# A change to a kernel

A Trainium2 kernel in Tile for eight cores. Each change is traced through the code before it is run; then its result is given, and at the end why.

## The inputs

From the reference program:

~~~python
D_MODEL = 2048
BATCH = 1
SEQ = 256
DEPTH = 1
CHUNK = 64
Q_BLOCK = 128
ROPE_THETA = 10000.0
EPS = 1e-6
DA_HEADS = 8
DA_HEAD_DIM = 128
DA_V_DIM = 2 * DA_HEAD_DIM
DA_QK_WIDTH = DA_HEADS * 2 * DA_HEAD_DIM
DA_WIDTH = DA_HEADS * DA_V_DIM
RW_HEAD_DIM = 64
RW_HEADS = D_MODEL // RW_HEAD_DIM
RW_WIDTH = RW_HEADS * RW_HEAD_DIM
RW_DECAY_RANK = max(32, int(round(math.sqrt(D_MODEL) * 1.8 / 32)) * 32)
RW_AAA_RANK = max(32, int(round(math.sqrt(D_MODEL) * 1.8 / 32)) * 32)
RW_GATE_RANK = max(32, int(round(0.6 * D_MODEL ** 0.8 / 32)) * 32)
RW_GN_EPS = 1e-5 * RW_HEAD_DIM
RW_TOTAL = 3 * RW_WIDTH + RW_DECAY_RANK + RW_AAA_RANK + RW_GATE_RANK
D_FF = -(-8 * D_MODEL // (3 * 256)) * 256
OFF_DA_Q = 0
OFF_DA_K = OFF_DA_Q + DA_QK_WIDTH
OFF_DA_V = OFF_DA_K + DA_QK_WIDTH
OFF_RW = OFF_DA_V + DA_WIDTH
OFF_GATE = OFF_RW + RW_TOTAL
N_IN = OFF_GATE + 2 * D_MODEL
kernel_name = "hybrid_diffattn_rwkv7_gated_block"
~~~

The reference program's inputs, by name, type and shape, before any split over the cores:

~~~text
x: bfloat16 [1, 256, 2048]
w_in: bfloat16 [1, 2048, 16832]
b_gate: bfloat16 [1, 4096]
g_mix_pre: bfloat16 [1, 2048]
g_mix_post: bfloat16 [1, 2048]
g_ffn_pre: bfloat16 [1, 2048]
g_ffn_post: bfloat16 [1, 2048]
da_lambda_q: bfloat16 [1, 2, 128]
da_lambda_k: bfloat16 [1, 2, 128]
da_subln_g: bfloat16 [1, 256]
rw_mu: bfloat16 [1, 6592]
rw_w0: bfloat16 [1, 2048]
rw_w_up: bfloat16 [1, 96, 2048]
rw_a0: bfloat16 [1, 2048]
rw_a_up: bfloat16 [1, 96, 2048]
rw_g_up: bfloat16 [1, 256, 2048]
rw_k_k: bfloat16 [1, 2048]
rw_k_a: bfloat16 [1, 2048]
rw_r_k: bfloat16 [1, 32, 64]
rw_ln_w: bfloat16 [1, 2048]
rw_ln_b: bfloat16 [1, 2048]
w_branch_a: bfloat16 [1, 2048, 2048]
w_branch_b: bfloat16 [1, 2048, 2048]
w_out: bfloat16 [1, 2048, 2048]
w_ffn_in: bfloat16 [1, 2048, 11264]
w_ffn_out: bfloat16 [1, 5632, 2048]
~~~

## The kernel

This version passes the check below. Parts that the changes do not touch are left out, as marked.

~~~python
import math
import numpy as np
import ml_dtypes
import concourse.bass as bass
from concourse import mybir
from contextlib import ExitStack
ACT = mybir.ActivationFunctionType
ALU = mybir.AluOpType
AX = mybir.AxisListType
BF = mybir.dt.bfloat16
F32 = mybir.dt.float32
ALL8 = ("core_a", "core_b", "hbm")
# ... lines 13 to 22 left out
def _consts():
    i = np.arange(128)
    same = (i[:, None] // 64) == (i[None, :] // 64)
    eye = np.eye(128)
# ... lines 27 to 49 left out
def kernel(tc, ins, outs):
    nc = tc.nc
    V, S, G, PE, SY = nc.vector, nc.scalar, nc.gpsimd, nc.tensor, nc.sync
    out = outs[0]
    mm = PE.matmul
    P = 128
    with tc.sbuf_pool(name="cst", bufs=1) as cp, \
         tc.sbuf_pool(name="wts", bufs=1) as wp, \
         tc.sbuf_pool(name="act", bufs=1) as ap, \
         tc.psum_pool(name="pacc", bufs=3) as pacc, \
         tc.psum_pool(name="prw", bufs=3) as prw, \
         tc.psum_pool(name="pat", bufs=2) as pat:
        def acc_tile(name):
            return pacc.tile([P, 2, 256], F32, name=name, tag="acc")
        def rw_tile(name, shape=(P, 512), dt=F32):
            return prw.tile(list(shape), dt, name=name, tag="rw")
        def at_tile(name, shape=(P, 512), dt=F32):
            return pat.tile(list(shape), dt, name=name, tag="at")
        ph1 = ExitStack()
        ph2 = ExitStack()
        p1a = ph1.enter_context(tc.sbuf_pool(name="ph1a", bufs=1))
        p1 = ph1.enter_context(tc.sbuf_pool(name="ph1", bufs=1))
# ... lines 72 to 79 stand in the diff
        cst_d = nc.inline_tensor(data, name="cst_tab")
        cst = cp.tile([P, data.shape[1]], BF, name="cst")
        def C(n):
            o, w = offs[n]
# ... lines 84 to 101 stand in the diff
        pid = SY.partition_id()
        W = ins["w_in"][0].rearrange("(k p) c -> p k c", p=P)
        wlow = ap.tile([P, 16, 128], BF, name="wlow", tag="wl")
        SY.dma_start(out=wlow[:], in_=W[:, :, bass.ds(pid * 56 + 12288, 128)])
        def load_w_dyn(name, off, pieces=2):
            t = wtile(name)
            n = 16 // pieces
            for i in range(pieces):
                SY.dma_start(out=t[:, i * n:(i + 1) * n, :],
                             in_=W[:, i * n:(i + 1) * n, bass.ds(pid * 256 + off, 256)])
# ... lines 112 to 121 stand in the diff
        vrow(56, ins["rw_a0"][0], 2)
        vrow(58, ins["rw_k_k"][0], 2)
        vrow(60, ins["rw_k_a"][0], 2)
        vrow(62, ins["rw_r_k"][0].rearrange("h d -> (h d)"), 2)
        vrow(64, ins["rw_ln_w"][0], 2)
        vrow(66, ins["rw_ln_b"][0], 2)
        vrow(75, ins["da_subln_g"][0], 2)
        vrow(16, ins["g_mix_post"][0], 16)
        vrow(32, ins["g_ffn_pre"][0], 16)
        wr = load_w_dyn("wr", 6144)
        SY.dma_start(out=cst[:, 128:], in_=cst_d[:, 128:])
        wv = load_w_dyn("wv", 10240)
        wu, au, gu = ins["rw_w_up"][0], ins["rw_a_up"][0], ins["rw_g_up"][0]
# ... lines 135 to 149 left out
        for T in range(2):
# ... lines 151 to 164 left out
        wov = ins["w_out"][0].rearrange("(k p) c -> p k c", p=P)
        for i in range(2):
            SY.dma_start(out=wo[:, :, i * 1024:(i + 1) * 1024], in_=wov[:, :, i * 1024:(i + 1) * 1024])
        FI = ins["w_ffn_in"][0].rearrange("(k p) c -> p k c", p=P)
        wfi = []
        for i in range(2):
            pair = []
            for gu_ in range(2):
                t = wtile(f"wf{i}{gu_}")
                for h in range(2):
                    SY.dma_start(out=t[:, h * 8:h * 8 + 8, :],
                                 in_=FI[:, h * 8:h * 8 + 8, bass.ds(pid * 704 + 5632 * gu_ + i * 256, 256)])
# ... lines 177 to 197 stand in the diff
                s = cc.sems[sem_i[0]]
# ... lines 199 to 205 stand in the diff
            V.tensor_copy(gmT[:], gps_[:])
            pT = cp.tile([P, 128], F32, name="pT")
            def pv(j):
                return pT[:, j:j + 1]
# ... lines 210 to 258 stand in the diff
                G.memset(pb[:, 1:2], 0.0)
# ... lines 260 to 289 stand in the diff
                S.activation(thw[:, f * 256:(f + 1) * 256], zw[:, f, :], ACT.Tanh, scale=0.5, bias=dv(8 + f))
# ... lines 291 to 304 stand in the diff
            L = p1a.tile([P, 512], F32, name="L", tag="L")
# ... lines 306 to 374 stand in the diff
            vps = rw_tile("vps", (P, 4, 128))
            for T in range(2):
# ... lines 377 to 405 stand in the diff
            mask_bd = C("bd").unsqueeze(1).broadcast_to([P, 2, 128])
            ABK = p1.tile([P, 8, 4, 128], BF, name="ABK", tag="big")
            ABs, AKs, ABr, AKr = ([ABK[:, 2 * j + T] for T in range(2)] for j in range(4))
            Wc = p1.tile([P, 2, 4, 64], BF, name="Wc", tag="Gp")
            Uu = p1.tile([P, 2, 4, 64], BF, name="Uu", tag="Bh")
            Uz, Wz = [None, None], [None, None]
            def amat(dst, Xz, T, part, mask):
                ps = rw_tile("amps", (P, 4, 128))
                for f in range(2):
# ... lines 415 to 421 stand in the diff
                for f in range(2):
                    for p in range(2):
                        mm(ps[:, f * 2 + p, :], AR[:, f * 2 + T, 0, :],
                           Bz[:, p, f * 256 + T * 128:f * 256 + T * 128 + 128], start=True, stop=True)
                XX = tp.tile([P, 4, 128], BF, name=f"XX{T}")
                V.tensor_tensor(XX[:], ps[:], mask_lo, ALU.mult)
                amat(AKs[T], Kz, T, 0, mask_us)
                Z = tp.tile([P, 4, 128], BF, name=f"Z{T}")
                ps = rw_tile("avps", (P, 4, 64))
                for f in range(2):
                    for p in range(2):
                        mm(ps[:, f * 2 + p, :], AKs[T][:, f * 2 + p, :], Vu[:, T, f, p * 64:p * 64 + 64], start=True, stop=True)
                S.copy(Z[:, :, 64:128], ps[:])
                G.tensor_copy(Z[:, :, 0:64], KAt[:, T].rearrange("p b c d -> p (b c) d"))
                XT = ABs[T]
                yield
                for lev in range(6):
                    if lev < 5:
                        xtp = rw_tile("xtp", (P, 4, 128))
                        for h in range(4):
                            mm(xtp[:, h, :], XX[:, h, :], XT[:, h, :], start=True, stop=True)
                        nxt = tp.tile([P, 4, 128], BF, name=f"XT{T}")
                        S.copy(nxt[:], xtp[:])
                        if lev < 4:
                            xp = rw_tile("xp", (P, 4, 128))
# ... lines 447 to 456 stand in the diff
                    if lev < 5:
                        zn = tp.tile([P, 4, 128], BF, name=f"Z{T}")
                        V.tensor_tensor(zn[:], zps[:], Z[:], ALU.add)
                        Z, XT = zn, nxt
                        if lev < 4:
                            XX = nx
                    else:
                        V.tensor_tensor(Wc[:, T], zps[:, :, 0:64], Z[:, :, 0:64], ALU.add)
                        V.tensor_tensor(Uu[:, T], zps[:, :, 64:128], Z[:, :, 64:128], ALU.add)
                    yield
# ... lines 467 to 490 stand in the diff
                for f in range(2):
                    proj(a[:, f, :], w, f * 128)
                if i == 0:
                    cr = p1.tile([P, 256], BF, name="cr")
                    sr = p1.tile([P, 256], BF, name="sr")
                    V.tensor_tensor(cr[:], C("cos"), rbc[:], ALU.mult)
                    V.tensor_tensor(sr[:], C("sin"), rbc[:], ALU.mult)
                ro = p1.tile([P, 2, 256], BF, name=f"ro{i}")
                ra = tp.tile([P, 2, 256], BF, name="ra", bufs=1)
                rb = tp.tile([P, 2, 256], BF, name="rb")
                qb = tp.tile([P, 2, 256], BF, name="qb", bufs=1)
                S.copy(qb[:], a[:])
                V.tensor_tensor(ra[:], qb[:], cr[:].unsqueeze(1).broadcast_to([P, 2, 256]), ALU.mult)
                G.tensor_tensor(rb[0:64], qb[64:128], sr[64:128].unsqueeze(1).broadcast_to([64, 2, 256]), ALU.mult)
                G.tensor_tensor(rb[64:128], qb[0:64], sr[0:64].unsqueeze(1).broadcast_to([64, 2, 256]), ALU.mult)
                V.tensor_tensor(ro[:], ra[:], rb[:], ALU.add)
                qk.append(ro)
            qr, kr = qk
            a = acc_tile("vv")
            vt = p1.tile([P, 2, 256], BF, name="vt")
            for t in range(2):
# ... lines 512 to 517 stand in the diff
                PE.transpose(xops[:, k, :], xow[:, k * 128:(k + 1) * 128], eye[0:32, 0:32])
            S.copy(xoT[:].rearrange("p t f b -> p f t b"), xops[:].rearrange("p f (t b) -> p f t b", t=2))
            ll = cp.tile([P, 2, 128], F32, name="ll")
            l2 = cp.tile([P, 2], F32, name="l2")
            lam = cp.tile([P, 1], F32, name="lam")
            G.tensor_tensor(ll[:], lam_t[:, 0:2, :], lam_t[:, 2:4, :], ALU.mult)
            V.tensor_reduce(l2[:], ll[:], AX.X, ALU.add)
            with tc.issue_after((pre6).ins):
                S.activation(l2[:], l2[:], ACT.Exp)
            V.tensor_tensor(lam[:], l2[:, 1:2], l2[:, 0:1], ALU.subtract)
# ... lines 528 to 534 stand in the diff
                    mm(sps[:, c, 0:nk], qr[:, c, t * 128:(t + 1) * 128], kr[:, c, 0:nk], start=True, stop=False)
                    mm(sps[:, c, 0:nk], C("mL"), C("mR")[:, 256 - nk:256], start=False, stop=True)
                nb = tp.tile([P, 2], F32, name="nb")
                V.tensor_reduce(nb[:], sps[:, :, 0:nk], AX.X, ALU.max, negate=True)
                V.tensor_scalar(nb[:], nb[:], scale, None, ALU.mult)
                pe = tp.tile([P, 2, 256], F32, name="pe", bufs=1)
                sm = tp.tile([P, 2], F32, name="sm")
                for c in range(2):
                    S.activation(pe[:, c, 0:nk], sps[:, c, 0:nk], ACT.Exp, scale=scale, bias=nb[:, c:c + 1], accum_out=sm[:, c:c + 1])
                V.reciprocal(sm[:], sm[:])
                V.tensor_tensor(sm[:, 1:2], sm[:, 1:2], lam[:], ALU.mult)
                pd = tp.tile([P, 256], BF, name="pd")
                V.tensor_scalar(pe[:, 0, 0:nk], pe[:, 0, 0:nk], sm[:, 0:1], None, ALU.mult)
                V.scalar_tensor_tensor(pd[:, 0:nk], pe[:, 1, 0:nk], sm[:, 1:2], pe[:, 0, 0:nk], ALU.mult, ALU.add)
                tps = at_tile("ptps", (P, 2, 128), BF)
# ... lines 550 to 553 left out
                ops_ = at_tile("ops", (P, 256))
                for b in range(t + 1):
                    mm(ops_[:], pdT[:, b, :], vt[:, b, :], start=b == 0, stop=b == t)
                so = tp.tile([P, 1], F32, name="so")
                rs = tp.tile([P, 1], F32, name="rs")
                oj = tp.tile([P, 256], BF, name="oj")
                S.activation(oj[:], ops_[:], ACT.Square, accum_out=so[:])
                V.tensor_scalar(so[:], so[:], 1.0 / 256, 1e-5, ALU.mult, ALU.add)
                G.tensor_tensor(rs[:], so[:], mhalf[:, 0:1], ALU.pow)
                on = tp.tile([P, 256], BF, name="on")
                V.tensor_scalar(on[:], ops_[:], rs[:], None, ALU.mult)
                otp = at_tile("otp", (P, 2, 128), BF)
# ... lines 566 to 571 stand in the diff
            for i, w in enumerate((wga, wgb)):
                a = acc_tile(f"g{i}")
                gt = ap.tile([P, 2, 256], BF, name=f"gate{i}")
                for f in range(2):
                    proj(a[:, f, :], w, f * 128)
                    gp = p1a.tile([P, 256], F32, name=f"gp{i}{f}", tag="tha" if f == 0 else "rn") if i == 0 else p1.tile([P, 256], F32, name=f"gp{i}{f}")
                    V.tensor_tensor(gp[:], a[:, f, :], rbc[:], ALU.mult)
                    gts.append((gt[:, f, :], gp, dv(16 + 2 * i + f)))
                tg.append(gt)
            Uz2 = p1a.tile([P, 2, 4, 128], BF, name="Uz2", tag="L")
            Wz2 = p1a.tile([P, 2, 4, 128], BF, name="Wz2", tag="thw")
            V.memset(Uz2[:], 0.0)
            V.memset(Wz2[:], 0.0)
            DG = p1.tile([P, 3, 2, 128], BF, name="DG")
            Gmm = p1.tile([P, 3, 2, 128], BF, name="Gmm")
            M1 = p1.tile([P, 3, 2, 128], BF, name="M1")
            for c in (1, 2):
                for f in range(2):
                    G.tensor_scalar(DG[:, c, f, :], eye, GC[:, f * 4 + c:f * 4 + c + 1], None, ALU.mult)
            bv = p1.tile([P, 512], BF, name="bv", tag="Gx")
            bonus()
# ... lines 593 to 604 stand in the diff
                for f in range(2):
                    mm(ps[:, f, :], Khz[:, q, T, f, :], Vu[:, T, f, :], start=True, stop=False)
                    mm(ps[:, f, :], Bhz[:, q, T, f, :], Uu[:, T, 2 * f:2 * f + 2, :].rearrange("p a b -> p (a b)"), start=False, stop=True)
                V.tensor_tensor(Gmm[:, c], ps[:], mask_bd, ALU.mult)
                if c:
                    ps = rw_tile("mps", (P, 2, 128))
                    for f in range(2):
                        mm(ps[:, f, :], Wc[:, T, 2 * f:2 * f + 2, :].rearrange("p a b -> p (a b)"), Bhz[:, q, T, f, :], start=True, stop=False)
                        mm(ps[:, f, :], eye, DG[:, c, f, :], start=False, stop=True)
                    V.tensor_tensor(M1[:, c], ps[:], mask_bd, ALU.mult)
            def chain(c):
                ps = rw_tile("sps", (P, 2, 128))
                for f in range(2):
                    mm(ps[:, f, :], eye, Gmm[:, c, f, :], start=True, stop=False)
                    mm(ps[:, f, :], M1[:, c, f, :], ST[c][:, f, :], start=False, stop=True)
                sn = p1.tile([P, 2, 128], BF, name=f"S{c + 1}")
                V.tensor_copy(sn[:], ps[:])
                ST.append(sn[:])
            def pad(T):
# ... lines 624 to 631 stand in the diff
                    for p in range(2):
                        mm(ps[:, f, :], Wz2[:, T, 2 * f + p, :], ABr[T][:, 2 * f + p, :], start=p == 0, stop=p == 1)
                V.tensor_tensor(Rh[:, T], ps[:], ARv[:, T, :, 1, :], ALU.add)
            glv = gT[:].rearrange("p (f t b) -> p t f b", f=2, b=128)
            prv = bv[:].rearrange("p (f t b) -> p t f b", f=2, b=128)
            vlt = p1.tile([P, 2, 2, 128], F32, name="vlt", tag="nn")
            ysqt = p1.tile([P, 2, 2, 128], BF, name="ysqt", tag="sq")
            def y_out(T):
                ysq = ysqt[:, T]
                yp = []
                for f in range(2):
                    yps = rw_tile("yps", (P, 128))
# ... lines 644 to 684 left out
            p2 = ph2.enter_context(tc.sbuf_pool(name="ph2", bufs=1, reuse_waits="tile"))
            tp = ph2.enter_context(tc.sbuf_pool(name="tp2", bufs=2, reuse_waits="tile"))
# ... lines 687 to 689 left out
            SRC = [p2.tile([P, 8, 16, 16], BF, name=f"SRC{T}") for T in range(2)]
# ... lines 691 to 696 left out
            for T in range(2):
# ... lines 698 to 704 left out
                for j in range(4):
# ... lines 706 to 710 left out
                    dst = SRC[T][:, :, 4 * j:4 * j + 4, :].rearrange("p s f t -> p f s t")
                    src = a[:].rearrange("p f (s t) -> p f s t", t=16)
                    if j % 2 == 0:
                        V.tensor_copy(dst, src)
                    else:
                        lcp = S.copy(dst, src)
                sm_ = cc.sems[sem_i[0]]
                sem_i[0] += 1
# ... lines 719 to 736 stand in the diff
                for h in range(2):
                    SY.dma_start(out=t[:, h * 8:h * 8 + 8, :],
                                 in_=FI[:, h * 8:h * 8 + 8, bass.ds(pid * 704 + 5632 * gu_ + 448, 256)])
                w45.append(t)
            w5 = p2.tile([P, 16, 2, 64], BF, name="w5")
            for gu_ in range(2):
                V.tensor_copy(w5[:, :, gu_, :], w45[gu_][:, :, 192:256])
            FO = ins["w_ffn_out"][0].rearrange("(r c) n -> r c n", c=704)
# ... lines 745 to 770 left out
            for T in range(2):
# ... lines 772 to 790 left out
                S.activation(sq2[:], x1[:], ACT.Square)
                for f in range(16):
                    mm(st2[:], onesb[:], sq2[:, f, :], start=f == 0, stop=f == 15)
                r2o = rs16(st2, f"r2o{T}")
                bcast(R2[:, T], r2o[:], "R p f -> S p R f", R2[:, T])
                x1t = p2.tile([16, 2048], BF, name=f"x1t{T}")
                for h in range(2):
                    xps = at_tile(f"x1ps{T}{h}", (16, 8, 128), BF)
                    for f in range(8):
                        PE.transpose(xps[:, f, :], x1[:, h * 8 + f, :], eye)
                    V.tensor_copy(x1t[:, h * 1024:(h + 1) * 1024], xps[:].rearrange("p a b -> p (a b)"))
                bcast(x1d[T][:, :], x1t[:], "R p f -> S (R p) f", x1d[T][:, :])
# ... lines 803 to 808 stand in the diff
                u = tp.tile([P, 256], BF, name="uu")
                def v(t):
                    w = t[0:n, 0:shape * 128]
                    return w if shape == 1 else w.rearrange("p (a b) -> p a b", b=128)
                V.tensor_tensor(v(g), gps, r2g, ALU.mult)
                with tc.issue_after((pre18b).ins):
                    S.activation(v(sg), v(g), ACT.Silu)
                V.tensor_tensor(v(u), ups, r2u, ALU.mult)
                V.tensor_tensor(dst, v(sg), v(u), ALU.mult)
# ... lines 818 to 824 left out
            for T in range(2):
# ... lines 826 to 846 left out
                sm_ = cc.sems[sem_i[0]]
                sem_i[0] += 1
                inc = cc.remote_dma_broadcast_einops(F3[T][0:64, 1:9, :], fo[T][2][:], remote_sem=sm_, repeat="R p f -> S p R f")
                inc += cc.remote_dma_broadcast_einops(F3[T][64:128, 0:8, :], fo[T][2][:], remote_sem=sm_, repeat="R p f -> S p R f")
                cc.wait_inc(sm_, inc, acquire=[F3[T][:]])
# ... lines 852 to 889 left out
~~~

## The check

Each version is built for the chip and then run in the instruction-level simulator with its race detector on. The run must end, and the outputs must be finite and agree with the reference within bounds. A version can fail by a data race, a semaphore race, a deadlock, NaN or inf, wrong values, a read of memory that it has not written, or a refusal by the build. The simulator fills memory that was never written with NaN and refuses most reads of bytes that still belong to an earlier tile. Tile gives a tile its slot at its first write; tiles of one tag take their slots in the order in which the code first writes them, while other ready work may be reordered; a deadlock over slots is found when the kernel is built.

## Change 1, to the kernel above

~~~diff
--- before.py
+++ after.py
@@ -72,8 +72,13 @@
         tp = ph1.enter_context(tc.sbuf_pool(name="tp1", bufs=2))
         xt = p1.tile([P, 2, 2048], BF, name="xt", tag="big")
         LOW = ap.tile([P, 8, 256], BF, name="LOW", tag="LOW")
+        cont = ap.tile([P, 4096], BF, name="cont", tag="cont")
+        wup = cont[:, 0:512].rearrange("p (a b) -> p a b", a=2)
+        aup = cont[:, 512:1280].rearrange("p (a b) -> p a b", a=3)
+        gup = cont[:, 1280:2560].rearrange("p (a b) -> p a b", a=5)
+        sgl = cont[:, 2560:3840].rearrange("p (a b) -> p a b", a=5)
         OA = ap.tile([P, 8, 512], BF, name="OA", tag="OA")
-        NW = 9
+        NW = 8
         def wtile(name):
             return wp.tile([P, 16, 256], BF, name=name, tag="w", bufs=NW)
         data, offs = _consts()
@@ -84,18 +89,14 @@
             return cst[:, o:o + w]
         pra = p1.tile([16, 128], BF, name="pra")
         prm = cp.tile([P, 128], BF, name="prm")
-        wup = p1a.tile([P, 2, 256], BF, name="wup")
-        aup = p1a.tile([P, 3, 256], BF, name="aup")
-        gup = p1a.tile([P, 5, 256], BF, name="gup")
         V.memset(prm[:], 0.0)
         V.memset(LOW[64:128], 0.0)
-        for t in (wup, aup, gup):
-            V.memset(t[:], 0.0)
+        V.memset(cont[:, 0:2560], 0.0)
         x = ins["x"][0]
         xv = x.rearrange("(t p) c -> p t c", p=P)
+        S.dma_start(out=cst[:, 0:128], in_=cst_d[:, 0:128])
         S.dma_start(out=xt[:, :, 0:512], in_=xv[:, :, 0:512])
         SY.dma_start(out=xt[:, :, 512:1024], in_=xv[:, :, 512:1024])
-        S.dma_start(out=cst[:, 0:128], in_=cst_d[:, 0:128])
         SY.dma_start(out=xt[:, :, 1024:1536], in_=xv[:, :, 1024:1536])
         S.dma_start(out=pra[:], in_=ins["g_mix_pre"][0].rearrange("(r c) -> r c", c=128))
         S.dma_start(out=xt[:, :, 1536:2048], in_=xv[:, :, 1536:2048])
@@ -112,10 +113,10 @@
             return t
         def vrow(r, apv, n):
             G.dma_start(out=prm[r:r + n, :], in_=apv.rearrange("(r c) -> r c", c=128))
-        wk = load_w_dyn("wk", 8192)
         for j, o in ((48, 0), (50, 2048), (52, 4096)):
             SY.dma_start(out=prm[j:j + 2, :], in_=ins["rw_mu"][0, bass.ds(pid * 256 + o, 256)].rearrange("(r c) -> r c", c=128))
         SY.dma_start(out=prm[72:73, 0:56], in_=ins["rw_mu"][0, bass.ds(pid * 56 + 6144, 56)].rearrange("(r c) -> r c", r=1))
+        wk = load_w_dyn("wk", 8192)
         for j, o in ((68, 0), (70, 2048)):
             SY.dma_start(out=prm[j:j + 2, :], in_=ins["b_gate"][0, bass.ds(pid * 256 + o, 256)].rearrange("(r c) -> r c", c=128))
         vrow(54, ins["rw_w0"][0], 2)
@@ -177,21 +178,20 @@
                 pair.append(t)
             wfi.append(pair)
         eye = C("eye")
+        onesb = cp.tile([P, 128], BF, name="onesb")
+        onesf = cp.tile([P, 128], F32, name="onesf")
         eyef = cp.tile([P, 128], F32, name="eyef")
-        onesf = cp.tile([P, 128], F32, name="onesf")
-        onesb = cp.tile([P, 128], BF, name="onesb")
-        V.tensor_copy(eyef[:], eye)
         V.memset(onesf[:], 1.0)
         V.memset(onesb[:], 1.0)
+        V.tensor_copy(eyef[:], eye)
         kcon = cp.tile([P, 4], F32, name="kcon")
-        V.memset(kcon[:, 0:1], -0.5)
         V.memset(kcon[:, 1:2], 1e-6)
         V.memset(kcon[:, 2:3], 10.0 * math.log(2.0))
         V.memset(kcon[:, 3:4], 64e-5)
         mhalf = cp.tile([P, 2], F32, name="mhalf")
         V.memset(mhalf[:], -0.5)
         colA = ExitStack()
-        cc = colA.enter_context(tc.collective(replica_groups=[list(range(8))], shared_outs=[LOW[:], OA[:]], sems=2))
+        cc = colA.enter_context(tc.collective(replica_groups=[list(range(8))], shared_outs=[LOW[:]], sems=1))
         if True:
             sem_i = [0]
             def bcast(dst, src, pattern, acquire):
@@ -199,7 +199,9 @@
                 sem_i[0] += 1
                 inc = cc.remote_dma_broadcast_einops(dst, src, remote_sem=s, repeat=pattern)
                 cc.wait_inc(s, inc, acquire=[acquire])
-            xg = ap.tile([P, 16, 256], BF, name="xg", tag="xg")
+            man = ExitStack()
+            man.enter_context(tc.manual_schedule(engines={mybir.EngineType.PE, mybir.EngineType.Activation}))
+            xg = p1.tile([P, 16, 256], BF, name="xg")
             gmT = cp.tile([P, 16], F32, name="gmT")
             gps_ = at_tile("gps_", (P, 16))
             mm(gps_[:], pra[:], eye[0:16, 0:16], start=True, stop=True)
@@ -210,49 +212,54 @@
             ss = cp.tile([P, 2], F32, name="ss")
             ss4 = cp.tile([P, 2, 2], F32, name="ss4")
             rstd = cp.tile([P, 2], F32, name="rstd")
+            tsrc = {}
             for kb in range(4):
-                ps = rw_tile(f"xps{kb}", (P, 4, 2, 128), BF)
-                for k4 in range(4):
-                    for t in range(2):
-                        k = kb * 4 + k4
-                        PE.transpose(ps[:, k4, t, :], xt[:, t, k * 128:(k + 1) * 128], eye)
+                ps = (rw_tile if kb < 3 else at_tile)(f"xps{kb}", (P, 4, 2, 128), BF)
                 for k4 in range(4):
                     k = kb * 4 + k4
-                    src = ps[:, k4].rearrange("p b c -> p (b c)")
-                    if k4 == 3:
-                        S.activation(xg[:, k, :], src, ACT.Copy, scale=gmT[:, k:k + 1])
-                    else:
-                        V.tensor_scalar(xg[:, k, :], src, gmT[:, k:k + 1], None, ALU.mult)
-            for t in range(2):
-                for hf in range(2):
-                    junk = tp.tile([P, 1024], BF, name="junk", bufs=1)
-                    S.activation(junk[:], xt[:, t, hf * 1024:(hf + 1) * 1024], ACT.Square, accum_out=ss4[:, hf, t:t + 1])
+                    for t in range(2):
+                        PE.transpose(ps[:, k4, t, :], xt[:, t, k * 128:(k + 1) * 128], eye)
+                    tsrc[k] = ps[:, k4].rearrange("p b c -> p (b c)")
+            def sqr(t, hf):
+                junk = p1.tile([P, 1024], BF, name="junk", tag="junk")
+                S.activation(junk[:], xt[:, t, hf * 1024:(hf + 1) * 1024], ACT.Square, accum_out=ss4[:, hf, t:t + 1])
+            def evx(k):
+                S.activation(xg[:, k, :], tsrc[k], ACT.Copy, scale=gmT[:, k:k + 1])
+            sqr(0, 0)
+            sqr(1, 0)
+            evx(3)
+            evx(7)
+            sqr(0, 1)
+            evx(11)
+            sqr(1, 1)
+            for k in range(16):
+                if k not in (3, 7, 11):
+                    V.tensor_scalar(xg[:, k, :], tsrc[k], gmT[:, k:k + 1], None, ALU.mult)
             V.tensor_tensor(ss[:], ss4[:, 0], ss4[:, 1], ALU.add)
             V.tensor_scalar(ss[:], ss[:], 1.0 / 2048, 1e-6, ALU.mult, ALU.add)
             G.tensor_tensor(rstd[:], ss[:], mhalf[:], ALU.pow)
             dg = cp.tile([P, 2, 128], F32, name="dg")
             for t in range(2):
                 V.tensor_scalar(dg[:, t, :], eyef[:], rstd[:, t:t + 1], None, ALU.mult)
+            def proj(ps, w, c0, rhs=xg):
+                for k in range(16):
+                    mm(ps, w[:, k, c0:c0 + 128], rhs[:, k, :], start=k == 0, stop=k == 15)
+            lps = at_tile("lps", (P, 256))
+            proj(lps[:], wlow, 0)
+            a1 = acc_tile("a1")
+            proj(a1[:, 0, :], wk, 0)
             rps = at_tile("rps", (P, 256))
             mm(rps[:], onesf[:], dg[:].rearrange("p a b -> p (a b)"), start=True, stop=True)
             rbc = cp.tile([P, 256], F32, name="rbc")
             V.tensor_copy(rbc[:], rps[:])
-            pps = at_tile("pps", (P, 128))
+            pps = rw_tile("pps", (P, 128))
             mm(pps[:], prm[:], eye, start=True, stop=True)
             V.tensor_copy(pT[:], pps[:])
             dp = cp.tile([P, 32], F32, name="dp")
             V.tensor_scalar(dp[:, 0:6], pT[:, 48:54], -1.0, 1.0, ALU.mult, ALU.add)
             V.tensor_scalar(dp[:, 6:7], pT[:, 72:73], -1.0, 1.0, ALU.mult, ALU.add)
-            V.tensor_scalar(dp[:, 8:12], pT[:, 54:58], 0.5, None, ALU.mult)
-            V.tensor_scalar(dp[:, 12:14], pT[:, 60:62], 0.5, None, ALU.mult)
-            V.tensor_scalar(dp[:, 14:16], pT[:, 60:62], -0.5, 1.0, ALU.mult, ALU.add)
-            V.tensor_scalar(dp[:, 16:20], pT[:, 68:72], 0.5, None, ALU.mult)
-            V.tensor_scalar(dp[:, 20:22], pT[:, 75:77], 0.8, None, ALU.mult)
             def dv(j):
                 return dp[:, j:j + 1]
-            def proj(ps, w, c0, rhs=xg):
-                for k in range(16):
-                    mm(ps, w[:, k, c0:c0 + 128], rhs[:, k, :], start=k == 0, stop=k == 15)
             def shift_mix(dst, ps, mu, om, n=P):
                 pb = tp.tile([P, 258], BF, name="pb", bufs=3)
                 pm = tp.tile([P, 256], BF, name="pm", bufs=3)
@@ -260,30 +267,36 @@
                 V.tensor_tensor(pb[:, 2:258], ps, rbc[:], ALU.mult)
                 S.activation(pm[:], pb[:, 1:257], ACT.Copy, scale=mu)
                 V.scalar_tensor_tensor(dst, pb[0:n, 2:258], om[0:n], pm[0:n, :], ALU.mult, ALU.add)
-            lps = acc_tile("lps")
-            proj(lps[:, 0, :], wlow, 0)
             lowx = ap.tile([64, 256], BF, name="lowx")
-            shift_mix(lowx[:], lps[:, 0, :], pv(72), dv(6), 64)
+            shift_mix(lowx[:], lps[:], pv(72), dv(6), 64)
             bcast(LOW[0:64], lowx[:], "R p f -> S p R f", LOW[:])
+            V.tensor_scalar(dp[:, 8:12], pT[:, 54:58], 0.5, None, ALU.mult)
+            V.tensor_scalar(dp[:, 12:14], pT[:, 60:62], 0.5, None, ALU.mult)
+            V.tensor_scalar(dp[:, 14:16], pT[:, 60:62], -0.5, 1.0, ALU.mult, ALU.add)
+            V.tensor_scalar(dp[:, 16:20], pT[:, 68:72], 0.5, None, ALU.mult)
+            V.tensor_scalar(dp[:, 20:22], pT[:, 75:77], 0.8, None, ALU.mult)
             rx = p1.tile([P, 2, 256], BF, name="rx")
             kx = p1.tile([P, 2, 256], BF, name="kx")
             vx = p1.tile([P, 2, 256], BF, name="vx")
-            for i, (dst, w) in ((1, (kx, wk)), (0, (rx, wr)), (2, (vx, wv))):
-                a = acc_tile(f"a{i}")
-                for f in range(2):
-                    proj(a[:, f, :], w, f * 128)
-                    shift_mix(dst[:, f, :], a[:, f, :], pv(48 + 2 * i + f), dv(2 * i + f))
             thl = p1a.tile([P, 2, 256], BF, name="thl")
-            sgl = p1a.tile([P, 5, 256], BF, name="sgl")
+            kk = p1a.tile([P, 512], BF, name="kk")
+            sq = p1.tile([P, 512], BF, name="sq", tag="sq")
+            proj(a1[:, 1, :], wk, 128)
+            shift_mix(kx[:, 0, :], a1[:, 0, :], pv(50), dv(2))
+            shift_mix(kx[:, 1, :], a1[:, 1, :], pv(51), dv(3))
+            for f in range(2):
+                V.tensor_scalar(kk[:, f * 256:(f + 1) * 256], kx[:, f, :], pv(58 + f), None, ALU.mult)
+            V.tensor_tensor(sq[:], kk[:], kk[:], ALU.mult)
+            a0 = acc_tile("a0")
+            proj(a0[:, 0, :], wr, 0)
+            proj(a0[:, 1, :], wr, 128)
             S.activation(thl[:], LOW[:, 0:2, :], ACT.Tanh)
-            S.activation(sgl[:], LOW[:, 3:8, :], ACT.Tanh, scale=0.5)
-            G.tensor_scalar(sgl[:], sgl[:], 0.5, 0.5, ALU.mult, ALU.add)
-            last_tanh = []
+            shift_mix(rx[:, 0, :], a0[:, 0, :], pv(48), dv(0))
+            shift_mix(rx[:, 1, :], a0[:, 1, :], pv(49), dv(1))
             thw = p1a.tile([P, 512], F32, name="thw", tag="thw")
             tha = p1a.tile([P, 512], BF, name="tha", tag="tha")
             zw = rw_tile("zw", (P, 2, 256))
             za = rw_tile("za", (P, 2, 256))
-            zg = rw_tile("zg", (P, 2, 256))
             for f in range(2):
                 for s in range(2):
                     mm(zw[:, f, :], wup[:, s, f * 128:(f + 1) * 128], thl[:, s, :], start=s == 0, stop=s == 1)
@@ -291,14 +304,13 @@
             for f in range(2):
                 for s in range(3):
                     mm(za[:, f, :], aup[:, s, f * 128:(f + 1) * 128], LOW[:, 1 + s, :], start=s == 0, stop=s == 2)
-                lt = S.activation(tha[:, f * 256:(f + 1) * 256], za[:, f, :], ACT.Tanh, scale=0.5, bias=dv(10 + f))
-            for f in range(2):
-                for s in range(5):
-                    mm(zg[:, f, :], gup[:, s, f * 128:(f + 1) * 128], sgl[:, s, :], start=s == 0, stop=s == 4)
-            with tc.issue_after((lt).ins):
-                pre6 = S.preload_act_table_set("natural_log_exp_and_others")
-            gT = p1.tile([P, 512], BF, name="gT")
-            S.copy(gT[:], zg[:].rearrange("p a b -> p (a b)"))
+                S.activation(tha[:, f * 256:(f + 1) * 256], za[:, f, :], ACT.Tanh, scale=0.5, bias=dv(10 + f))
+            S.activation(sgl[:], LOW[:, 3:8, :], ACT.Tanh, scale=0.5)
+            pre6 = S.preload_act_table_set("natural_log_exp_and_others")
+            nps = rw_tile("nps")
+            mm(nps[:], C("bd"), sq[:], start=True, stop=True)
+            a2 = acc_tile("a2")
+            proj(a2[:, 0, :], wv, 0)
             c_dec = math.exp(-0.5) / 2
             lw = thw
             V.tensor_scalar(lw[:], thw[:], -c_dec, -c_dec, ALU.mult, ALU.add)
@@ -306,69 +318,48 @@
             V.tensor_tensor_scan(L[:], C("rst"), lw[:], 0.0, ALU.mult, ALU.add)
             Lx = lw
             V.tensor_tensor(Lx[:], L[:], lw[:], ALU.subtract)
-            kk = p1a.tile([P, 512], BF, name="kk")
-            sq = p1.tile([P, 512], BF, name="sq", tag="sq")
-            for f in range(2):
-                V.tensor_scalar(kk[:, f * 256:(f + 1) * 256], kx[:, f, :], pv(58 + f), None, ALU.mult)
-            V.tensor_tensor(sq[:], kk[:], kk[:], ALU.mult)
-            nps = rw_tile("nps")
-            mm(nps[:], C("bd"), sq[:], start=True, stop=True)
             nn = p1.tile([P, 512], F32, name="nn", tag="nn")
             V.tensor_scalar(nn[:], nps[:], 1e-24, float(2 ** 20), ALU.max, ALU.mult)
-            with tc.issue_after((pre6).ins):
-                S.activation(nn[:], nn[:], ACT.Ln)
             rn = p1a.tile([P, 512], BF, name="rn", tag="rn")
-            S.activation(rn[:], nn[:], ACT.Exp, scale=-0.5, bias=kcon[:, 2:3])
             Gp = p1.tile([P, 512], BF, name="Gp", tag="Gp")
             Gm = p1.tile([P, 512], BF, name="Gm")
             Gx = p1.tile([P, 512], BF, name="Gx", tag="Gx")
             GC = cp.tile([P, 8], F32, name="GC")
-            with tc.issue_after((pre6).ins):
-                S.activation(Gx[:], Lx[:], ACT.Exp)
-            with tc.issue_after((pre6).ins):
-                S.activation(Gm[:], L[:], ACT.Exp, scale=-1.0)
-            with tc.issue_after((pre6).ins):
-                S.activation(GC[:], L[:].rearrange("p (c t) -> p c t", t=64)[:, :, 63], ACT.Exp)
-            with tc.issue_after((pre6).ins):
-                S.activation(Gp[:], L[:], ACT.Exp)
+            S.activation(nn[:], nn[:], ACT.Ln)
+            S.activation(rn[:], nn[:], ACT.Exp, scale=-0.5, bias=kcon[:, 2:3])
+            S.activation(Gm[:], L[:], ACT.Exp, scale=-1.0)
+            S.activation(Gx[:], Lx[:], ACT.Exp)
+            S.activation(Gp[:], L[:], ACT.Exp)
+            S.activation(GC[:], L[:].rearrange("p (c t) -> p c t", t=64)[:, :, 63], ACT.Exp)
+            shift_mix(vx[:, 0, :], a2[:, 0, :], pv(52), dv(4))
             kkn = kk
             V.tensor_tensor(kkn[:], kk[:], rn[:], ALU.mult)
+            an = p1a.tile([P, 512], BF, name="an")
+            V.tensor_scalar(an[:], tha[:], -0.5, -0.5, ALU.mult, ALU.add)
+            kb_ = an
+            V.tensor_tensor(kb_[:], kkn[:], an[:], ALU.mult)
             AR = p1.tile([P, 4, 2, 128], BF, name="AR")
             def v4(t):
                 return t[:].rearrange("p (a b) -> p a b", b=128)
+            Kz = p1.tile([P, 2, 512], BF, name="Kz")
+            Bz = p1.tile([P, 2, 512], BF, name="Bz")
+            G.memset(Bz[:], 0.0)
+            G.memset(Kz[:], 0.0)
+            for p in range(2):
+                sl = slice(64 * p, 64 * p + 64)
+                V.tensor_tensor(Bz[sl, p, :], kb_[sl, :], Gm[sl, :], ALU.mult)
             V.tensor_tensor(AR[:, :, 0, :], v4(kkn), v4(Gx), ALU.mult)
-            V.tensor_tensor(AR[:, :, 1, :], rx[:].rearrange("p f (t b) -> p (f t) b", b=128), v4(Gp), ALU.mult)
-            an = p1a.tile([P, 512], BF, name="an")
-            G.tensor_scalar(an[:], tha[:], -0.5, -0.5, ALU.mult, ALU.add)
-            kb_ = an
-            V.tensor_tensor(kb_[:], kkn[:], an[:], ALU.mult)
             ak = p1a.tile([P, 512], BF, name="ak")
             for f in range(2):
                 V.tensor_scalar(ak[:, f * 256:(f + 1) * 256], tha[:, f * 256:(f + 1) * 256], dv(12 + f), dv(14 + f), ALU.mult, ALU.add)
             kp = ak
             V.tensor_tensor(kp[:], kx[:].rearrange("p a b -> p (a b)"), ak[:], ALU.mult)
-            Kz = p1.tile([P, 2, 512], BF, name="Kz")
-            Bz = p1.tile([P, 2, 512], BF, name="Bz")
-            G.memset(Kz[:], 0.0)
-            G.memset(Bz[:], 0.0)
-            for p in range(2):
-                sl = slice(64 * p, 64 * p + 64)
-                V.tensor_tensor(Bz[sl, p, :], kb_[sl, :], Gm[sl, :], ALU.mult)
             for p in range(2):
                 sl = slice(64 * p, 64 * p + 64)
                 V.tensor_tensor(Kz[sl, p, :], kp[sl, :], Gm[sl, :], ALU.mult)
-            Gh = p1.tile([P, 512], BF, name="Gh")
-            V.tensor_tensor(Gh[:].rearrange("p (c t) -> p c t", t=64), Gm[:].rearrange("p (c t) -> p c t", t=64),
-                            GC[:].unsqueeze(2).broadcast_to([P, 8, 64]), ALU.mult)
-            Kh = p1.tile([P, 512], BF, name="Kh", tag="Kh")
-            Bh = p1.tile([P, 512], BF, name="Bh", tag="Bh")
-            V.tensor_tensor(Bh[:], kb_[:], Gh[:], ALU.mult)
-            V.tensor_tensor(Kh[:], kp[:], Gh[:], ALU.mult)
-            rr = p1.tile([P, 512], BF, name="rr")
-            for f in range(2):
-                G.tensor_scalar(rr[:, f * 256:(f + 1) * 256], rx[:, f, :], pv(62 + f), None, ALU.mult)
-            rkr = rr
-            G.tensor_tensor(rkr[:], rr[:], kp[:], ALU.mult)
+            proj(a2[:, 1, :], wv, 128)
+            shift_mix(vx[:, 1, :], a2[:, 1, :], pv(53), dv(5))
+            man.close()
             Vz = p1.tile([P, 2, 2, 2, 128], BF, name="Vz")
             G.memset(Vz[:], 0.0)
             Vu = p1.tile([P, 2, 2, 128], BF, name="Vu")
@@ -377,29 +368,12 @@
                 for f in range(2):
                     mm(vps[:, T * 2 + f, :], vx[:, f, T * 128:(T + 1) * 128], C("cen"), start=True, stop=True)
             S.copy(Vu[:].rearrange("p a b c -> p (a b) c"), vps[:])
-            Vzf = Vz[:].rearrange("p a b c d -> p (a b) (c d)")
-            Vuf = Vu[:].rearrange("p a b c -> p (a b) c")
-            G.tensor_copy(Vzf[:, :, 0:64], Vuf[:, :, 0:64])
-            G.tensor_copy(Vzf[:, :, 192:256], Vuf[:, :, 64:128])
             KAt = p1a.tile([P, 2, 2, 2, 64], BF, name="KAt")
             tps = rw_tile("tps", (P, 4, 128), BF)
             for T in range(2):
                 for f in range(2):
                     PE.transpose(tps[:, T * 2 + f, :], AR[:, f * 2 + T, 0, :], eye)
-            V.tensor_copy(KAt[:].rearrange("p a b c d -> p (a b) (c d)"), tps[:])
-            Khz = p1.tile([P, 2, 2, 2, 128], BF, name="Khz")
-            Bhz = p1.tile([P, 2, 2, 2, 128], BF, name="Bhz")
-            G.memset(Khz[:], 0.0)
-            G.memset(Bhz[:], 0.0)
-            for src, dst in ((Kh, Khz), (Bh, Bhz)):
-                tps = rw_tile("tps", (P, 4, 128), BF)
-                for T in range(2):
-                    for f in range(2):
-                        o = f * 256 + T * 128
-                        PE.transpose(tps[:, T * 2 + f, :], src[:, o:o + 128], eye)
-                for q in range(2):
-                    sl = slice(64 * q, 64 * q + 64)
-                    S.copy(dst[sl, q].rearrange("p a b c -> p (a b) c"), tps[sl])
+            S.copy(KAt[:].rearrange("p a b c d -> p (a b) (c d)"), tps[:])
             mask_us = C("ups").unsqueeze(1).broadcast_to([P, 4, 128])
             mask_ui = C("upi").unsqueeze(1).broadcast_to([P, 4, 128])
             mask_lo = C("lo").unsqueeze(1).broadcast_to([P, 4, 128])
@@ -415,7 +389,10 @@
                     for p in range(2):
                         o = f * 256 + T * 128
                         mm(ps[:, f * 2 + p, :], Xz[:, p, o:o + 128], AR[:, f * 2 + T, part, :], start=True, stop=True)
-                V.tensor_tensor(dst, ps[:], mask, ALU.mult)
+                if mask is None:
+                    S.copy(dst, ps[:])
+                else:
+                    V.tensor_tensor(dst, ps[:], mask, ALU.mult)
             def chunk_solve(T):
                 amat(ABs[T], Bz, T, 0, mask_us)
                 ps = rw_tile("xps", (P, 4, 128))
@@ -447,10 +424,7 @@
                             for h in range(4):
                                 mm(xp[:, h, :], XT[:, h, :], XX[:, h, :], start=True, stop=True)
                             nx = tp.tile([P, 4, 128], BF, name=f"XX{T}")
-                            if T == 0:
-                                S.copy(nx[:], xp[:])
-                            else:
-                                V.tensor_copy(nx[:], xp[:])
+                            S.copy(nx[:], xp[:])
                     zps = rw_tile("zps", (P, 4, 128))
                     for h in range(4):
                         mm(zps[:, h, :], XT[:, h, :], Z[:, h, :], start=True, stop=True)
@@ -467,24 +441,19 @@
             def bonus():
                 bps = rw_tile("bps")
                 mm(bps[:], C("bd"), rkr[:], start=True, stop=True)
-                V.tensor_tensor(bv[:], bps[:], vx[:].rearrange("p a b -> p (a b)"), ALU.mult)
+                S.copy(bv[:], bps[:])
+                G.tensor_tensor(bv[:], bv[:], vx[:].rearrange("p a b -> p (a b)"), ALU.mult)
                 for f in range(2):
                     sl = slice(f * 256, f * 256 + 256)
-                    V.scalar_tensor_tensor(bv[:, sl], bv[:, sl], pv(66 + f), gT[:, sl], ALU.add, ALU.mult)
-                    V.tensor_scalar(gT[:, sl], gT[:, sl], pv(64 + f), None, ALU.mult)
+                    S.activation(bv[:, sl], bv[:, sl], ACT.Identity, bias=pv(66 + f))
+                G.tensor_tensor(bv[:], bv[:], gT[:], ALU.mult)
+                for f in range(2):
+                    sl = slice(f * 256, f * 256 + 256)
+                    S.activation(gT[:, sl], gT[:, sl], ACT.Copy, scale=pv(64 + f))
             def rparts(T):
-                amat(ABr[T], Bz, T, 1, mask_ui)
-                amat(AKr[T], Kz, T, 1, mask_ui)
-            g0, g1 = chunk_solve(0), chunk_solve(1)
-            next(g0)
-            next(g0)
-            next(g1)
-            for _ in range(5):
-                next(g0)
-                next(g1)
-            next(g1)
-            rparts(0)
-            rparts(1)
+                for dst, Xz in ((AKr[T], Kz), (ABr[T], Bz)):
+                    amat(dst, Xz, T, 1, None)
+                    G.tensor_tensor(dst, dst, mask_ui, ALU.mult)
             qk = []
             for i, w in enumerate((wq, wkk)):
                 a = acc_tile(f"qk{i}")
@@ -512,6 +481,12 @@
                 for k in range(16):
                     mm(a[:, t, :], xg[:, k, t * 128:(t + 1) * 128], wvv[:, k, :], start=k == 0, stop=k == 15)
                 S.activation(vt[:, t, :], a[:, t, :], ACT.Copy, scale=rstd[:, t:t + 1])
+            g0, g1 = chunk_solve(0), chunk_solve(1)
+            next(g0)
+            next(g0)
+            next(g1)
+            next(g0)
+            next(g1)
             xoT = cp.tile([P, 2, 16, 16], BF, name="xoT")
             xops = at_tile("xops", (P, 16, 32), BF)
             for k in range(16):
@@ -528,7 +503,7 @@
             V.tensor_scalar(lam[:], lam[:], -0.2, None, ALU.add)
             scale = 128 ** -0.5
             oaT = ap.tile([P, 2, 256], BF, name="oaT")
-            for t in range(2):
+            def softmax(t):
                 nk = 128 * (t + 1)
                 sps = at_tile("sps", (P, 2, 256))
                 for c in range(2):
@@ -566,6 +541,66 @@
                 for f in range(2):
                     PE.transpose(otp[:, f, :], on[:, f * 128:(f + 1) * 128], eye)
                     S.activation(oaT[:, f, t * 128:(t + 1) * 128], otp[:, f, :], ACT.Copy, scale=dv(20 + f))
+            softmax(0)
+            next(g0)
+            next(g1)
+            next(g0)
+            next(g1)
+            softmax(1)
+            next(g0)
+            next(g1)
+            next(g0)
+            next(g1)
+            next(g1)
+            V.tensor_tensor(AR[:, :, 1, :], rx[:].rearrange("p f (t b) -> p (f t) b", b=128), v4(Gp), ALU.mult)
+            rparts(0)
+            rparts(1)
+            Gh = p1.tile([P, 512], BF, name="Gh")
+            V.tensor_tensor(Gh[:].rearrange("p (c t) -> p c t", t=64), Gm[:].rearrange("p (c t) -> p c t", t=64),
+                            GC[:].unsqueeze(2).broadcast_to([P, 8, 64]), ALU.mult)
+            Kh = p1.tile([P, 512], BF, name="Kh", tag="Kh")
+            Bh = p1.tile([P, 512], BF, name="Bh", tag="Bh")
+            V.tensor_tensor(Bh[:], kb_[:], Gh[:], ALU.mult)
+            V.tensor_tensor(Kh[:], kp[:], Gh[:], ALU.mult)
+            Khz = p1.tile([P, 2, 2, 2, 128], BF, name="Khz")
+            Bhz = p1.tile([P, 2, 2, 2, 128], BF, name="Bhz")
+            G.memset(Khz[:], 0.0)
+            G.memset(Bhz[:], 0.0)
+            for src, dst in ((Kh, Khz), (Bh, Bhz)):
+                tps = rw_tile("tps", (P, 4, 128), BF)
+                for T in range(2):
+                    for f in range(2):
+                        o = f * 256 + T * 128
+                        PE.transpose(tps[:, T * 2 + f, :], src[:, o:o + 128], eye)
+                for q in range(2):
+                    sl = slice(64 * q, 64 * q + 64)
+                    S.copy(dst[sl, q].rearrange("p a b c -> p (a b) c"), tps[sl])
+            Vzf = Vz[:].rearrange("p a b c d -> p (a b) (c d)")
+            Vuf = Vu[:].rearrange("p a b c -> p (a b) c")
+            G.tensor_copy(Vzf[:, :, 0:64], Vuf[:, :, 0:64])
+            G.tensor_copy(Vzf[:, :, 192:256], Vuf[:, :, 64:128])
+            V.tensor_scalar(sgl[:], sgl[:], 0.5, 0.5, ALU.mult, ALU.add)
+            zg = rw_tile("zg", (P, 2, 256))
+            for f in range(2):
+                for s in range(5):
+                    mm(zg[:, f, :], gup[:, s, f * 128:(f + 1) * 128], sgl[:, s, :], start=s == 0, stop=s == 4)
+            gT = p1.tile([P, 512], BF, name="gT")
+            S.copy(gT[:], zg[:].rearrange("p a b -> p (a b)"))
+            rr = p1.tile([P, 512], BF, name="rr")
+            for f in range(2):
+                V.tensor_scalar(rr[:, f * 256:(f + 1) * 256], rx[:, f, :], pv(62 + f), None, ALU.mult)
+            rkr = rr
+            G.tensor_tensor(rkr[:], rr[:], kp[:], ALU.mult)
+            colA.close()
+            OB = ap.tile([P, 2, 8, 256], BF, name="OB", tag="cont")
+            H2 = ap.tile([P, 2, 8, 256], BF, name="H2")
+            R2 = ap.tile([P, 2, 8, 16], F32, name="R2")
+            RX = [ap.tile([P, 8, 256], BF, name="RX0", tag="LOW"), ap.tile([P, 8, 256], BF, name="RX1", tag="wl")]
+            x1d = [nc.dram_tensor(f"x1_all{T}", [128, 2048], BF) for T in range(2)]
+            colO = ExitStack()
+            cc = colO.enter_context(tc.collective(replica_groups=[list(range(8))], shared_outs=[
+                OA[:], OB[:], RX[0][:], RX[1][:], H2[:], R2[:], x1d[0][:, :], x1d[1][:, :]], sems=11))
+            sem_i[0] = 0
             bcast(OA[:], oaT[:].rearrange("p a b -> p (a b)"), "R p f -> S p R f", OA[:])
             tg = []
             gts = []
@@ -593,12 +628,6 @@
             Rh = p1.tile([P, 2, 2, 128], BF, name="Rh", tag="Kh")
             ARv = AR[:].rearrange("p (f t) a b -> p t f a b", f=2)
             ST = [None, Gmm[:, 0]]
-            colA.close()
-            OB = ap.tile([P, 2, 8, 256], BF, name="OB", tag="xg")
-            RX = [ap.tile([P, 8, 256], BF, name="RX0", tag="LOW"), ap.tile([P, 8, 256], BF, name="RX1", tag="wl")]
-            colO = ExitStack()
-            cc = colO.enter_context(tc.collective(replica_groups=[list(range(8))], shared_outs=[OB[:], RX[0][:], RX[1][:]], sems=4))
-            sem_i[0] = 0
             def chunk_state(c):
                 T, q = c // 2, c % 2
                 ps = rw_tile("gps", (P, 2, 128))
@@ -624,8 +653,8 @@
                 for dz, du in ((Uz2, Uu), (Wz2, Wc)):
                     dzf = dz[:, T].rearrange("p (f c) i -> p f (c i)", f=2)
                     duf = du[:, T].rearrange("p (f c) i -> p f c i", f=2)
-                    G.tensor_copy(dzf[:, :, 0:64], duf[:, :, 0, :])
-                    G.tensor_copy(dzf[:, :, 192:256], duf[:, :, 1, :])
+                    S.copy(dzf[:, :, 0:64], duf[:, :, 0, :])
+                    S.copy(dzf[:, :, 192:256], duf[:, :, 1, :])
             def rhat(T):
                 ps = rw_tile("rhps", (P, 2, 128))
                 for f in range(2):
@@ -719,18 +748,11 @@
                 inc = cc.remote_dma_broadcast_einops(RX[T][:], SRC[T][:].rearrange("p s f t -> p s (f t)"),
                                                      remote_sem=sm_, rearrange="R p S f -> S p R f")
                 cc.wait_inc(sm_, inc, acquire=[RX[T][:]])
-            colO.close()
-            H2 = ap.tile([P, 2, 8, 256], BF, name="H2", tag="OA")
-            R2 = p2.tile([P, 2, 8, 16], F32, name="R2")
             F1 = [p2.tile([P, 8, 4, 128], BF, name=f"F1{T}") for T in range(2)]
             F2 = [p2.tile([P, 8, 128], BF, name=f"F2{T}") for T in range(2)]
             F3 = [p2.tile([P, 9, 128], BF, name=f"F3{T}") for T in range(2)]
-            x1d = [nc.dram_tensor(f"x1_all{T}", [128, 2048], BF) for T in range(2)]
             Y = [p2.tile([P, 8, 258], BF, name=f"Y{t}") for t in range(2)]
-            shared = [H2[:], R2[:], F1[0][:], F1[1][:], F2[0][:], F2[1][:], F3[0][:], F3[1][:],
-                      x1d[0][:, :], x1d[1][:, :], Y[0][:], Y[1][:]]
-            cc = ph2.enter_context(tc.collective(replica_groups=[list(range(8))], shared_outs=shared, sems=14))
-            sem_i[0] = 0
+            shared = [F1[0][:], F1[1][:], F2[0][:], F2[1][:], F3[0][:], F3[1][:], Y[0][:], Y[1][:]]
             w45 = []
             for gu_ in range(2):
                 t = wtile(f"w45{gu_}")
@@ -803,6 +825,9 @@
                 G.dma_start(out=X1[:, T, :], in_=x1d[T][:, :])
             with tc.issue_after((lex[-1]).ins):
                 pre18b = S.preload_act_table_set("silu_and_others")
+            colO.close()
+            cc = ph2.enter_context(tc.collective(replica_groups=[list(range(8))], shared_outs=shared, sems=8))
+            sem_i[0] = 0
             def glu(dst, gps, ups, r2g, r2u, n, shape):
                 g = tp.tile([P, 256], F32, name="gg")
                 sg = tp.tile([P, 256], BF, name="gs")
~~~

### Trace

1. Inventory, in diff order.
 - Hunk 1: `wup`, `aup`, `gup`, `sgl` become views of `cont` (`ap`, tag `cont`); `NW` 9 to 8.
 - Hunk 2: one memset over `cont[:, 0:2560]`; the first `cst` DMA moves up.
 - Hunk 3: `wk` load moves below `rw_mu`.
 - Hunk 4: constants reordered; the `kcon[:, 0:1]` memset removed; collective A has `LOW` only, 1 semaphore.
 - Hunk 5: manual schedule on PE and Activation; `xg` goes to `p1`.
 - Hunk 6: transposes into 3 `rw` and 1 `at` bank, evictions reordered, `lps` and `pps` change pools.
 - Hunks 7 to 9: low-rank, key, decay and exponential work reordered; `Gh`, `Kh`, `Bh`, `rr` and the `AR` part 1 multiply removed here.
 - Hunk 10: `Khz`/`Bhz` removed here.
 - Hunks 11 to 13: masks by `S.copy` plus GpSimd; `nx` by `S.copy`; `bonus` split; the solve loop removed.
 - Hunks 14 to 16: solves start after `vt`, interleave with `softmax`; then `AR` part 1, `rparts`, `Bh`, `Kh`, `Khz`, `Bhz`, `zg`; collective O opens with 11 semaphores.
 - Hunks 17 to 20: old collective O removed, `pad` on ScalarE, phase-2 collective shrinks to 8 semaphores and opens later.

2. Hunks 1 and 2, views. 512 + 768 + 1280 = 2560 columns cover `wup`, `aup`, `gup`; `sgl` takes 2560 to 3840 of 4096. The memset covers exactly the three padded tables. `sgl` is fully written by its Tanh before `V.tensor_scalar(sgl[:], sgl[:], 0.5, 0.5, ...)` reads it. `OB` under tag `cont` is 2*8*256*2 = 8192 bytes, equal to `cont`, and the last reads of `cont` are the `zg` matmuls, ahead of `OB` in the code.

3. Hunk 4. Who still reads `kcon[:, 0:1]`? The printed reads use `kcon[:, 2:3]`; the remaining lines are left out, so this is undecided. `eyef`, `onesf` and `onesb` are all written before their printed reads.

4. Hunk 6, PSUM slots. `rw` has 3 banks: xps0, xps1, xps2, then `pps`, `zw`, `za`. `at` has 2: `gps_`, xps3, then `lps`, `rps`. Can PE in fixed order block? `lps` needs `gps_` free, which `V.tensor_copy(gmT[:], gps_[:])` gives. `rps` needs xps3 free, given by evictions k = 12 to 15 on VectorE, and those need only `gmT` and the transposes. `pps` needs xps0 evicted: k = 0 to 2 on VectorE, k = 3 by `evx(3)`. None needs a later PE instruction. Each bf16 transpose bank holds 4*2*128*2 = 2048 bytes, one bank.

5. Manual order, ACT. `evx(11)` waits for xps2; `sqr(1, 1)` feeds `ss`, `rstd`, `dg`, then `rps`. The first `pm` of `shift_mix` waits for `rbc`. PE places `lps` and `a1` half 0 before `rps`, both needing only `xg` and weights. Then `thl` waits for the broadcast of `lowx`, whose mix is earlier on ACT. No backward edge appears. For `nps`, the `zw` and `za` readers precede `pre6` on ACT, and `sq` needs only `kx`; acyclic as well.

6. Weight slots. With 8 slots and eight projection weights ahead, `wf00` would follow `wk` if the left-out loads are in the named order. Their release is by projections. The exact list is left out, so nothing more is drawn.

7. Tag `Gp`. `Wc` has `tag="Gp"` in `p1` with `bufs=1`, and is first written at level 5. `Gp`'s last read, the `AR[:, :, 1, :]` multiply, has moved below those levels in the code. Is that a cycle? The multiply needs `rx`, `Gp` and the `AR` tile, none of which depends on `Wc`. After `man.close()` VectorE work may be reordered, so the multiply can issue first and free the slot. The moved read alone does not force a stop.

8. Tag `Bh`. The unchanged line is `Uu = p1.tile([P, 2, 4, 64], BF, name="Uu", tag="Bh")`, and the added line is `Bh = p1.tile([P, 512], BF, name="Bh", tag="Bh")`. Both are 1024 bytes, in the one slot of that tag. Previously `V.tensor_tensor(Bh[:], kb_[:], Gh[:], ALU.mult)` stood above the solves and the `Bhz` transposes read it out before `Uu`. Which write comes first now?

9. Run the generators. Each has one yield before the loop, then six per-level yields. g0: the two early `next` calls run setup and level 0; the next runs level 1; two after `softmax(0)` run levels 2 and 3; two after `softmax(1)` run levels 4 and 5. g1: the first runs setup, then level 0; two run levels 1 and 2; three run levels 3, 4 and 5. Level 5 executes `V.tensor_tensor(Uu[:, T], zps[:, :, 64:128], Z[:, :, 64:128], ALU.add)` for both T. Only after these calls does the code reach `Gh`, then `Bh`. First writes of one tag keep code order, so `Uu` takes the slot and `Bh` must wait for it.

10. When is `Uu` released? Its readers are `pad`'s `S.copy(dzf...)` and, in `chunk_state`, `mm(ps[:, f, :], Bhz[:, q, T, f, :], Uu[...]...)`. That matmul reads `Bhz`, written by `S.copy(dst[sl, q]...)` from transposes of `Bh`. So writing `Bh` needs `Uu` released; that needs the matmul; the matmul needs `Bhz`; `Bhz` needs `Bh`. Could reordering write `Bh` early, as in step 7? No: there the moved instruction was a read of the older tile, here it is the first write of the younger tile in the tag. There is no second slot: the pool has `bufs=1` and neither tile call overrides it.

11. Tag `Kh` for contrast: `Kh` is written, transposed into `Khz`, and `Rh` (tag `Kh`) follows in `rhat`. That order is safe.

12. Remaining places. `rparts` copies unmasked PSUM to bf16 SBUF by ScalarE, then GpSimd multiplies in SBUF only: legal. `bonus` likewise takes PSUM through `S.copy` before GpSimd. `pad` moves to ScalarE, SBUF to SBUF. `OA` is broadcast after collective O opens with it in `shared_outs`. The 11 semaphores cannot be counted with lines left out. Space growth in phase 1 is small and the total cannot be formed.

13. Weighing. The cycle of step 10 does not depend on timing and is met while slots are assigned at the build, before anything executes. The unseen `kcon` column would come later. The forecast is a deadlock over the `Bh` slot, found at the build.

Verdict before the run: it deadlocks (chance of passing: 4 in 100).

### Result

The version deadlocked.

~~~text
concourse.bass_interp.DeadlockException: Deadlock detected!
Tile OB_1136 (needed by I-1141, InstRemoteDMABroadcastHostgenTriggerAnt from kernel.py::601) is waiting for a slot of tag 'cont' of pool 'act' (bufs=1); all of that tag's slots are held by cont_123.
Tile Bh_1095 (needed by I-1096, InstTensorTensor from kernel.py::563) is waiting for a slot of tag 'Bh' (without tag= or offset=, a tile's tag is its name) of pool 'ph1' (bufs=1); all of that tag's slots are held by Uu_572.
Tile w451_1589 (needed by I-1590, InstDMACopy from kernel.py::760) is waiting for a slot of tag 'w' of pool 'wts' (bufs=8); all of that tag's slots are held by w450_1586, wba_197, wbb_200, wf00_206, wf01_209, wf10_212, wf11_215, wo_203.
If the tiles on a line above must be live at the same time, raise bufs= for their tag or give some of them another tag.
Core 0, ins I-1110, InstMatmult from kernel.py::574 deadlocked waiting for instruction I-1096, InstTensorTensor from kernel.py::563 to complete in instruction I-1110
Core 0, ins I-1111, InstMatmult from kernel.py::574 deadlocked waiting for instruction I-1096, InstTensorTensor from kernel.py::563 to complete in instruction I-1111
Core 0, ins I-1111, InstMatmult from kernel.py::574 deadlocked waiting for instruction I-1110, InstMatmult from kernel.py::574 to start in instruction I-1111
Core 0, ins I-1112, InstMatmult from kernel.py::574 deadlocked waiting for instruction I-1110, InstMatmult from kernel.py::574 to start in instruction I-1112
Core 0, ins I-1113, InstMatmult from kernel.py::574 deadlocked waiting for instruction I-1112, I
~~~

## Trying a fix

Step 10 found this fault. The message's third line is its cycle: `Bh_1095`, needed by I-1096, waits for tag `Bh` (`bufs=1`) held by `Uu_572`. The core lines start at matmul I-1110, waiting on I-1096, and are cut. The repair lends `Bh` tag `Gx`, idle between `Gx` and `bv`.

~~~diff
--- before.py
+++ after.py
@@ -560,5 +560,5 @@
                             GC[:].unsqueeze(2).broadcast_to([P, 8, 64]), ALU.mult)
             Kh = p1.tile([P, 512], BF, name="Kh", tag="Kh")
-            Bh = p1.tile([P, 512], BF, name="Bh", tag="Bh")
+            Bh = p1.tile([P, 512], BF, name="Bh", tag="Gx")
             V.tensor_tensor(Bh[:], kb_[:], Gh[:], ALU.mult)
             V.tensor_tensor(Kh[:], kp[:], Gh[:], ALU.mult)
~~~

`Gx` is last read by the `AR` part 0 multiply, `Bh` dies at its transposes, and `bv` is first written in `bonus()` below. All three take 1024 bytes, so space does not grow. `OB_1136` waits for `cont`, whose `zg` readers follow the blocked transposes, and should clear with them. The wait of `w451_1589` with eight weight slots likely clears too, but rests partly on left-out lines. The left-out `kcon` readers remain a risk. Chance of passing: 82 in 100.

The patched version passed the check.

The run confirms the cure: with `Bh` in tag `Gx` the circular wait is gone, and the `cont` and `w` waits cleared with it, though the `w451_1589` forecast rested partly on left-out lines. The version was not run on a chip. The reordering of the change stays, with no added space; `bv` now waits for the transposes of `Bh`. A tag of its own for `Bh` would avoid that wait for 1024 more bytes per partition.

## Why change 1 failed

The deciding rule is that tiles of one tag are first written in code order, and it comes from the statement of the check. With one slot, a younger tile cannot be written before the older one is released, however ready its inputs are. In the kernel before the change, `Bh` was written and transposed above the solves, which protected its sharing with `Uu`.

On a chip. The build stops while the instructions are being ordered, so no program exists and nothing reaches a chip.

The trace in hindsight. Step 10 decided it, on the level count of step 9, which recounts correctly.

Step 6 supposes `wf00` behind eight weights, in the slot of `wk`. The message lists `wba_197`, `wbb_200` and `wo_203` in tag `w`, numbered below `wf00_206`, so likely eleven weights precede it. That step rested on left-out lines.

The result bears out step 7: no wait of `Wc` for `Gp` is listed, and the patched version passed with the `AR[:, :, 1, :]` multiply left below the solves. The `kcon` doubt of step 3 was not reached by the failing version; the patched version leaves those lines and the semaphore counts of step 12 as they are and passed, so neither is a fault for the check.

To carry over. When a tile's first write is moved past another tile of the same tag, redo the tag's order of first writes, then check whether any use of the tile whose slot it now needs depends on the tile that now waits.
